# A change to a kernel

A Trainium2 kernel in Tile for eight cores. Each change is traced through the code before it is run; then its result is given, and at the end why.

## The inputs

From the reference program:

~~~python
D_MODEL = 1024
BATCH = 1
SEQ = 1024
DEPTH = 1
GRID_W = 64
CTX_LEN = 256
NA_HEADS = 8
NA_DH = 64
NA_W = NA_HEADS * NA_DH
NA_KH = 8
NA_KW = 16
GDN_HEADS = 4
GDN_DK = 128
GDN_DV = 128
GDN_W = GDN_HEADS * GDN_DV
GDN_QKV_W = 2 * GDN_HEADS * GDN_DK + GDN_W
GDN_CHUNK = 64
CONV_K = 5
ROPE_AXIS_DIM = GDN_DK // 2
ROPE_BASE = 10000.0
EPS = 1e-6
MIX_W = NA_W + GDN_W
IN_WIDTHS = (NA_W, NA_W, NA_W, NA_W, GDN_QKV_W, GDN_W, 2 * GDN_HEADS, 2 * GDN_HEADS)
IN_DIM = sum(IN_WIDTHS)
IN_SPLITS = tuple(int(s) for s in np.cumsum(IN_WIDTHS)[:-1])
kernel_name = 'hybrid_natten_gdn_diffusion_block'
_drawn_inputs = setup_float32
def setup_float32(seed: int = 0) -> dict:
    key = jax.random.key(0)
    ks = jax.random.split(key, 16)
    f32 = jnp.float32
    nrm = lambda kk, shape, s: jax.random.normal(kk, shape, f32) * s
    x = nrm(ks[0], (BATCH, SEQ, D_MODEL), 1.0)
    c = nrm(ks[1], (BATCH, D_MODEL), 1.0)
    ctx = nrm(ks[2], (BATCH, CTX_LEN, D_MODEL), 1.0)
    c_ctx = nrm(ks[3], (D_MODEL,), 1.0)
    w_ada = nrm(ks[4], (DEPTH, D_MODEL, 3 * D_MODEL), 0.5 * D_MODEL ** -0.5)
    b_ada = nrm(ks[5], (DEPTH, 3 * D_MODEL), 0.01)
    g_pre = 1.0 + nrm(ks[6], (DEPTH, D_MODEL), 0.02)
    g_post = 1.0 + nrm(ks[7], (DEPTH, D_MODEL), 0.02)
    w_in = nrm(ks[8], (DEPTH, D_MODEL, IN_DIM), D_MODEL ** -0.5)
    conv_w = nrm(ks[9], (DEPTH, CONV_K, GDN_QKV_W), CONV_K ** -0.5)
    rpb = nrm(ks[10], (DEPTH, NA_HEADS, 2 * NA_KH - 1, 2 * NA_KW - 1), 0.1)
    A_log = jnp.log(jax.random.uniform(ks[11], (DEPTH, 2, GDN_HEADS), f32, 1.0, 16.0))
    dt = jnp.exp(jax.random.uniform(ks[12], (DEPTH, 2, GDN_HEADS), f32,
                                    math.log(1e-3), math.log(1e-1)))
    dt_bias = dt + jnp.log(-jnp.expm1(-dt))
    gdn_norm_w = 1.0 + nrm(ks[13], (DEPTH, GDN_DV), 0.02)
    w_out = nrm(ks[14], (DEPTH, MIX_W, D_MODEL), MIX_W ** -0.5)
    return {'x': x, 'c': c, 'ctx': ctx, 'c_ctx': c_ctx, 'w_ada': w_ada, 'b_ada': b_ada,
            'g_pre': g_pre, 'g_post': g_post, 'w_in': w_in, 'conv_w': conv_w, 'rpb': rpb,
            'A_log': A_log, 'dt_bias': dt_bias, 'gdn_norm_w': gdn_norm_w, 'w_out': w_out}
def setup_float32(seed=0):
    import zlib
    import numpy as np
    out = dict(_drawn_inputs(seed))
    spreads = {}
    factors = {'b_ada': 4.821, 'g_pre': 6.551, 'g_post': 8.0, 'rpb': 8.0, 'gdn_norm_w': 8.0}
    for name, (base, spread) in spreads.items():
        noise = np.random.default_rng([zlib.crc32(name.encode()), seed]).standard_normal(out[name].shape)
        drawn = base * np.exp(spread * noise) if base else spread * noise
        out[name] = jnp.asarray(drawn.astype(out[name].dtype))
    for name, factor in factors.items():
        out[name] = (out[name] * factor).astype(out[name].dtype)
    return out
def setup_inputs():
    return {k: jnp.asarray(v).astype(jnp.bfloat16) for k, v in setup_float32(0).items()}
~~~

## The kernel

This version passes the check below. Parts that the changes do not touch are left out, as marked.

~~~python
import numpy as np
import ml_dtypes
from concourse import mybir
import concourse.bass as bass
from concourse.libnrt import get_dma_mask_from_physical, logical_to_physical_core_id
from concourse.kernels.custom_comms.mesh import (
    tile_mesh_allgather_device,
    tile_mesh_alltoall_device,
)
AF = mybir.ActivationFunctionType
ALU = mybir.AluOpType
AX = mybir.AxisListType
BF = mybir.dt.bfloat16
HF = mybir.dt.float16
F32 = mybir.dt.float32
NEG = -1.0e30
G8 = [list(range(8))]
KSET = [(0, 4), (0, 4), (0, 5), (1, 6), (2, 7), (3, 8), (4, 8), (4, 8)]
LEVELS = [1, 2, 4, 8, 16, 32, 64]
def input_shard_spec():
    a8 = ("core_a", "core_b", "hbm")
    return {"w_ada": (None, None, a8), "x": (None, a8, None), "ctx": (None, a8, None)}
def _bf(a):
    return np.ascontiguousarray(np.asarray(a, np.float32).astype(ml_dtypes.bfloat16))
def _hf(a):
    return np.ascontiguousarray(np.asarray(a, np.float32).astype(np.float16))
def _mkap(ap, dims):
    from concourse.ap import AP
    return AP(tensor=ap.tensor, offset=ap.offset, ap=dims)
def _peers(arm):
    base = arm.logical - arm.logical % 8
    def to(r):
        ph = logical_to_physical_core_id(base + r, arm.node_id_4)
        return ph % 8, get_dma_mask_from_physical(int(arm) % 128, ph)
    return arm.logical % 8, to
def _arrivals(arm):
    base = arm.logical - arm.logical % 8
    me = int(arm) % 128
    return sum(bin(get_dma_mask_from_physical(logical_to_physical_core_id(base + q, arm.node_id_4), me)).count("1") for q in range(8))
def _tables():
# ... lines 41 to 53 left out
    C = np.concatenate([np.cos(ar), np.cos(ar), np.cos(ac), np.cos(ac)], 1)
    S = np.concatenate([-np.sin(ar), np.sin(ar), -np.sin(ac), np.sin(ac)], 1)
# ... lines 56 to 69 left out
    lm = np.zeros((128, 7, 64), np.float32)
    for l, b in enumerate(LEVELS):
        nb = np.arange(64) // b
        lm[:, l, :] = -1.0 * ((j[:, None] // b) == (2 * nb[None, :] + 1))
# ... lines 74 to 80 left out
    for bi, (dl, mk) in enumerate(deltas):
# ... lines 82 to 88 left out
        nm[:, bi, :] = np.where(ok, 0.0, -NEG)
    t["nmask"] = _bf(nm)
    return t
def kernel(tc, ins, outs):
    nc = tc.nc
    out = outs[0]
    T = _tables()
    D = {k: nc.inline_tensor(v, name="tb_" + k) for k, v in T.items()}
    sy = nc.sync
    from contextlib import ExitStack
    with ExitStack() as es:
# ... lines 100 to 102 left out
        dp = es.enter_context(tc.tile_pool(name="dp", bufs=1, space=bass.MemoryType.DRAM))
        tmp = es.enter_context(tc.sbuf_pool(name="tmp", bufs=1))
        def bank(dt=F32, name="b"):
            return ps.tile([128, 512 if dt == F32 else 1024], dt, name=name, tag="b")
        def t_(shape, dt=HF, name=None, tag=None):
            return sb.tile(shape, dt, name=name, tag=tag or name)
# ... lines 109 to 132 left out
        ch = t_([128, 704], name="ch")
        ident, rev = ch[:, 0:128], ch[:, 128:256]
        lmask = ch[:, 256:704].rearrange("p (l c) -> p l c", l=7)
        pid = sy.partition_id()
# ... lines 137 to 151 left out
        def ldg(s):
            sy.dma_start(out=wg[:, :, s, :], in_=wv[:, :, bass.ds(hd * 128 + (2048 + 512 * s), 128)])
# ... lines 154 to 172 left out
        scr = dp.tile([1, 640], BF, name="scr")
        Brev = t_([128, 14, 64], BF, name="Brev")
        sel = t_([42, 1280], name="sel")
        nmask = t_([128, 12, 128], BF, name="nmask")
        def warm(n, rhs):
            wm = bank(F32, "wm")
            w = rhs.shape[-1]
            for _ in range(n):
                last = nc.tensor.matmul(wm[:, 0:w], identb, rhs, start=True, stop=True)
            return last
# ... lines 183 to 187 left out
        def pt_(shape, name, dt=F32):
            return sb.tile(shape, dt, name=name)
        junk = tmp.tile([128, 1024], BF, name="junk", tag="junk", bufs=2)
        junk2 = tmp.tile([128, 1024], BF, name="junkb", tag="junk", bufs=2)
# ... lines 192 to 196 left out
        def rstd(r_, c_, n_):
            nc.vector.tensor_tensor(out=r_[:], in0=ss[0:n_, c_:c_ + 1], in1=ss[0:n_, c_ + 1:c_ + 2], op=ALU.add)
            nc.vector.tensor_scalar(out=r_[:], in0=r_[:], scalar1=1.0 / 1024, scalar2=1e-6, op0=ALU.mult, op1=ALU.add)
            return nc.gpsimd.tensor_tensor(out=r_[:], in0=r_[:], in1=nhalf[0:n_, 0:1], op=ALU.pow)
# ... lines 201 to 210 left out
        pX = [ps2.tile([128, 1024], F32, name=f"pX{i}", tag="na") for i in range(2)]
        def px_(k):
            return pX[k // 2 % 2][:, (k // 4 * 2 + k % 2) * 128:(k // 4 * 2 + k % 2) * 128 + 128]
# ... lines 214 to 223 left out
        def send_h(cc, h):
            return cc.remote_dma_broadcast_einops(hT[h][:].rearrange("p r k c -> p r (k c)"), hs[h][:].rearrange("p k c -> p (k c)"),
                                                  remote_sem=cc.sems[h], repeat="R p f -> S p R f")
# ... lines 227 to 251 left out
        ldg(2)
        Xm = [t_([128, 7, 5, 128], name=f"Xm{g}") for g in range(2)]
        wtm = t_([128, 8, 208], BF, name="wtm")
        sy.dma_start(out=alog[:, 0:1], in_=ins["A_log"][0].rearrange("d h -> (d h)")[bass.ds(dr * 4 + hd, 1)].partition_broadcast(128))
# ... lines 256 to 289 left out
        nc.vector.tensor_tensor(out=madd[:], in0=mall[:].rearrange("p r (j v) -> p (r j) v", v=2),
                                in1=pvs[:, 16:40].unsqueeze(2).to_broadcast([128, 24, 2]), op=ALU.add)
        Gm = t_([128, 8, 2], F32, name="Gm")
        nc.vector.scalar_tensor_tensor(out=Gm[:], in0=madd[:, 8:16, :], scalar=1.0, in1=pvs[:, 40:48].unsqueeze(2).to_broadcast([128, 8, 2]),
                                       op0=ALU.add, op1=ALU.mult)
        shb = t_([128, 8], name="shb")
        nc.vector.tensor_copy(out=shb[:], in_=madd[:, 0:8, 0])
        wgs = t_([128, 8, 3, 128], name="wgs")
        def scaled(dst, src, k, eng):
            if eng == "v":
                return nc.vector.tensor_scalar(out=dst, in0=src, scalar1=Gm[:, k, 0:1], scalar2=None, op0=ALU.mult)
            if eng == "p":
                return nc.gpsimd.tensor_scalar(out=dst, in0=src, scalar1=Gm[:, k, 0:1], scalar2=None, op0=ALU.mult)
            return nc.scalar.activation(out=dst, in_=src, func=AF.Identity, scale=Gm[:, k, 0:1])
        for k in range(8):
            scaled(wgs[:, k, 0:2], wg[:, k, 0:2], k, "vva"[k % 3])
        hct = t_([128, 8, 32], F32, name="hct")
        nc.vector.tensor_tensor(out=hct[:], in0=pC[:, 0:256].rearrange("p (k c) -> p k c", k=8), in1=Gm[:, :, 1:2].to_broadcast([128, 8, 32]), op=ALU.mult)
        hsd = nc.vector.tensor_tensor(out=hsc[:], in0=hct[:], in1=madd[:, 0:8, 1:2].to_broadcast([128, 8, 32]), op=ALU.add)
        with tc.issue_after(rscp.ins):
            for g in range(2):
                xmz = nc.gpsimd.memset(Xm[g][:, 0], 0.0)
        with tc.issue_after(xmz.ins):
            incs += [send_h(cc, h) for h in (1, 2, 3)]
# ... lines 314 to 324 left out
        with tc.issue_after(trig.ins):
            nc.gpsimd.memset(ch[0:1, 0:1], 0.0)
            nc.gpsimd.memset(wtm[0:1, :, 192:193], 0.0)
            for w_ in (ropet, wtm, wqk, tri, gnw, wout, nmask, sel):
                nc.gpsimd.memset(w_[(slice(0, 1),) + (slice(None),) + (slice(0, 1),) * (len(w_.shape) - 2)], 0.0)
            nc.gpsimd.dma_start(out=scr[:, :], in_=zpad[:])
# ... lines 331 to 344 left out
        def rev_rp(aft):
            with tc.issue_after(aft.ins):
                nc.gpsimd.tensor_copy(out=rp[:, 1, :], in_=_mkap(rv, [list(rv.ap[0]), [-1, 31]]))
        sy.dma_start(out=sel[:], in_=D["sel"][:, :])
        sy.dma_start(out=nmask[:], in_=D["nmask"][:, :, :])
        wd = t_([128, 15, 128], name="wd")
        es2 = ExitStack()
# ... lines 352 to 369 left out
        DT = [t_([128, 5, 128], name=f"DT{g}") for g in range(2)]
        lm5 = t_([128, 7, 5, 64], name="lm5")
        offd = t_([128, 128], name="offd")
        AU = [t_([128, 5, 128], name=f"AU{g}") for g in range(2)]
        def inits(aft):
            with tc.issue_after(aft.ins):
                for g in range(2):
                    nc.gpsimd.tensor_copy(out=Dm[g][:], in_=ident.unsqueeze(1).to_broadcast([128, 5, 128]))
                    nc.gpsimd.tensor_copy(out=DT[g][:], in_=ident.unsqueeze(1).to_broadcast([128, 5, 128]))
                for g in range(2):
                    pass
                nc.gpsimd.tensor_scalar(out=offd[:], in0=ident, scalar1=-1.0, scalar2=1.0, op0=ALU.mult, op1=ALU.add)
                for l in range(7):
                    nc.gpsimd.tensor_copy(out=lm5[:, l], in_=lmask[:, l:l + 1, :].to_broadcast([128, 5, 64]))
        O = t_([128, 14, 128], name="O")
        R = t_([128, 14, 128], name="R")
        OFF = (0, 4, 9)
        def chunk(s, n, d):
            if n < 2:
                return (O, R)[n][:, OFF[s] + 4, :]
            a = (n - 2) % 4
            return (O if n < 6 else R)[:, bass.ds(d * (3 - 2 * a) + a + OFF[s], 1), :].rearrange("p a b -> p (a b)")
        def QN(n, d):
            return chunk(0, n, d)
        ec = [0]
        def evac(out, in_):
            if ec[0] % 2 == 0:
                nc.scalar.copy(out=out, in_=in_)
            else:
                nc.vector.tensor_copy(out=out, in_=in_)
            ec[0] += 1
        def hx(k, lo, n):
            return hT[k // 2][:, lo:lo + n, k % 2, :]
        pbs = pt_([128, 3, 4], "pbs")
        def shift_rows(dst, w_, n):
            for k in range(8):
                nc.tensor.matmul(dst, w_(k), shb[:, k:k + 1].to_broadcast([128, n]), start=k == 0, stop=k == 7)
        def proj_own():
            pb = bank(F32, "pb")
            pj = {s: bank(F32, f"pj{s}") for s in (1, 0, 2)}
            for s in range(2):
                shift_rows(pb[:, 4 * s:4 * s + 4], lambda k: wg[:, k, s, :], 4)
            warm(2, cb[:])
            pjl = [None]
            def pj_(k, sl):
                for s in sl:
                    pjl[0] = nc.tensor.matmul(pj[s][:].rearrange("p (a b) -> p a b", b=128), wgs[:, k, s, :], hT[k // 2][:, bass.ds(dr_t * 4, 4), k % 2, :], start=k == 0, stop=k == 7)
            for k in range(2):
                pj_(k, (1, 0))
            with tc.issue_after(pjl[0].ins):
                shift_rows(pb[:, 8:12], lambda k: wg[:, k, 2, :], 4)
            for k in range(2):
                pj_(k, (2,))
# ... lines 423 to 433 left out
        def proj_c():
            pj = bank(F32, "pj")
            for s in (1, 2):
                for k in range(8):
                    nc.tensor.matmul(pj[:, (s - 1) * 132:s * 132], wg[:, k, s, :], hc[:, k, bass.ds(dr_t * 128, 132)], start=k == 0, stop=k == 7)
            return nc.vector.tensor_copy(out=rawc[:], in_=pj[:, 0:264].rearrange("p (s c) -> p s c", s=2))
        def conv(s):
            pc = bank(F32, "pc")
            for a in (1, 2, 0, 3):
                for tap in range(5):
                    nc.tensor.matmul(pc[:, a * 128:(a + 1) * 128], rawx[:, s, a * 128 + tap:a * 128 + tap + 128], wd[:, s * 5 + tap, :], start=tap == 0, stop=tap == 4)
            nc.scalar.activation(out=O[:, OFF[s]:OFF[s] + 4, :], in_=pc[:].rearrange("p (a b) -> p a b", b=128), func=AF.Silu)
        def conv_c():
            pc = bank(F32, "pcc")
            for s in (1, 2):
                for tap in range(5):
                    nc.tensor.matmul(pc[:, (s - 1) * 128:s * 128], rawc[:, s - 1, tap:tap + 128], wd[:, s * 5 + tap, :], start=tap == 0, stop=tap == 4)
            return nc.scalar.activation(out=O[:, 8:14:5, :], in_=pc[:, 0:256].rearrange("p (a b) -> p a b", b=128), func=AF.Silu)
        Bq = t_([128, 12, 128], BF, name="Bq")
        def Bn(h):
            d0, n = ((0, 4), (4, 3), (1, 5))[h]
            v = Brev[:, 2 * d0, 63:64]
            return _mkap(v, [list(v.ap[0]), [128, n], [64, 2], [-1, 64]])
        zs = t_([128, 8, 128], name="zs")
        def tokproj(n):
            pz = bank(F32, "pz")
            w = 64 if n < 2 else 192
            pzv = pz[:, 0:2 * w].rearrange("p (a c) -> p a c", a=2)
            for a in range(2):
                for k in range(8):
                    h = hc[:, k, a * 128 + 2:a * 128 + 130] if n < 2 else hT[k // 2][:, n + a - 2, k % 2, :]
                    nc.tensor.matmul(pz[:, a * w:(a + 1) * w], h, wtm[:, k, 0:w], start=k == 0, stop=k == 7)
            if n >= 2:
                zt = tmp.tile([128, 2, 128], F32, name="zt", tag="zt", bufs=1)
                nc.scalar.activation(out=zt[:], in_=pzv[:, :, 64:192], func=AF.Tanh, scale=0.5)
                nc.vector.scalar_tensor_tensor(out=zs[:, n - 2:n, :], in0=zt[:], scalar=1.0, in1=pzv[:, :, 64:192], op0=ALU.add, op1=ALU.mult)
            nc.vector.tensor_scalar(out=Vaug[:, n:n + 2, :], in0=pzv[:, :, 0:64], scalar1=0.5, scalar2=None, op0=ALU.mult)
        def baproj():
# ... lines 472 to 476 left out
            pb = bank(F32, "pba")
            def part(lo, hi):
                for n in range(lo, hi):
                    for k in range(8):
                        h = hc[:, k, 128 * n + 2:128 * n + 130] if n < 2 else hT[k // 2][:, n - 2, k % 2, :]
                        nc.tensor.matmul(pb[:, 2 * n:2 * n + 2], h, wba[:, k, :], start=k == 0, stop=k == 7)
# ... lines 483 to 487 left out
            nc.vector.tensor_copy(out=bsel[:], in_=pb[:, 0:20].rearrange("p (n c) -> p c n", c=2))
            for lo, hi in ((0, 2), (2, 10)):
                v = bsel[:, 0:1, hi - 1:hi]
                back = _mkap(v, [list(v.ap[0]), [10, 2], [-1, hi - lo]])
                nc.vector.tensor_tensor(out=bdif[:, :, lo:hi], in0=back, in1=bsel[:, :, lo:hi], op=ALU.subtract)
            nc.vector.scalar_tensor_tensor(out=bsel[:], in0=bdif[:], scalar=dirf[:, 128:129], in1=bsel[:], op0=ALU.mult, op1=ALU.add)
            yield bsel[:].rearrange("p c n -> p (c n)")
        sk = [t_([128, 4], F32, name=f"sk{i}") for i in range(3)]
        def sumsq(src, dst, n, mul):
            for a in range(n):
                jk = tmp.tile([128, 128], HF, name="jk", tag="jk", bufs=2)
                nc.scalar.activation(out=jk[:], in_=src[:, a, :], func=AF.Square, accum_out=dst[:, a:a + 1])
            nc.vector.tensor_scalar(out=dst[:, 0:n], in0=dst[:, 0:n], scalar1=mul, scalar2=mul * 1e-6, op0=ALU.mult, op1=ALU.add)
            return nc.gpsimd.tensor_tensor(out=dst[:, 0:n], in0=dst[:, 0:n], in1=nhalf[:, 0:n], op=ALU.pow)
        def l2n(src, dst, n):
            for a in range(n):
                li = nc.vector.tensor_scalar(out=src[:, a, :], in0=src[:, a, :], scalar1=dst[:, a:a + 1], scalar2=None, op0=ALU.mult)
            return li
        def do_rope(xv):
            r1_ = tmp.tile([128, 4, 128], HF, name="r1_", tag="r1_", bufs=2)
            r2_ = tmp.tile([128, 4, 128], HF, name="r2_", tag="r2_", bufs=2)
            nc.vector.tensor_tensor(out=r1_[:], in0=xv, in1=rope[:, 0, :, :], op=ALU.mult)
            xw = xv.rearrange("p a (x h d) -> p (a x) h d", x=2, h=2)
            sw = rope[:, 1, :, :].rearrange("p a (x h d) -> p (a x) h d", x=2, h=2)
            rw = r2_[:].rearrange("p a (x h d) -> p (a x) h d", x=2, h=2)
            for h in range(2):
                nc.vector.tensor_tensor(out=rw[:, :, h, :], in0=xw[:, :, 1 - h, :], in1=sw[:, :, h, :], op=ALU.mult)
            nc.vector.tensor_tensor(out=xv, in0=r1_[:], in1=r2_[:], op=ALU.add)
# ... lines 516 to 518 left out
        npj = {}
        def na_proj(g, part=None):
            n = 512 if g < 2 else 256
            if part != 1:
                npj[g] = bank(F32, "pj")
            pj = npj[g]
            for k in range(8) if part is None else range(4 * part, 4 * part + 4):
                if g < 2:
                    napl[0] = nc.tensor.matmul(pj[:].rearrange("p (a b) -> p a b", b=128), wqk[:, k, :], hx(k, 4 * g, 4), start=k == 0, stop=k == 7)
                else:
                    nc.tensor.matmul(pj[:, 0:256], wqk[:, k, :], hc[:, k, 2:258], start=k == 0, stop=k == 7)
            if part == 0:
                return
            if g < 2:
                nc.scalar.mul(out=qa[:, g * 512:g * 512 + n], in_=pj[0:64, 0:n], mul=-0.125)
            nc.vector.tensor_copy(out=ka[:, g * 512:g * 512 + n], in_=pj[64:128, 0:n])
        pjl_ = proj_own()
        ph = bank(F32, "ph")
        esp = ExitStack()
        esp.enter_context(tc.issue_after(pjl_.ins))
        for s in range(3):
            for k in range(8):
                e = hT[k // 2][:, 3, k % 2, 126:128]
                e = _mkap(e, [list(e.ap[0]), [256 - 126, 2], [1, 2]])
                nc.tensor.matmul(ph[:, 4 * s:4 * s + 4].rearrange("p (a b) -> p a b", a=2), wgs[:, k, s, :], e, start=k == 0, stop=k == 7)
        esp.close()
        phv = pt_([128, 3, 4], "phv")
        nc.vector.tensor_tensor(out=phv[:], in0=ph[:, 0:12].rearrange("p (s t) -> p s t", t=4), in1=pbs[:], op=ALU.add)
        nc.vector.tensor_scalar(out=rawx[:, :, 0:2], in0=phv[:, :, 0:2], scalar1=dirf[:, 128:129], scalar2=None, op0=ALU.mult)
        rwi = nc.vector.tensor_scalar(out=rawx[:, :, 514:516], in0=phv[:, :, 2:4], scalar1=dirf[:, 129:130], scalar2=None, op0=ALU.mult)
        with tc.issue_after(rwi.ins):
            nc.vector.tensor_copy(out=hc[:, :, 2:258].rearrange("p k (s c) -> p s k c", c=32), in_=hTc[:])
        for k in range(8):
            hk = hT[k // 2][:, :, k % 2, :]
            e = "vvvapppp"[k]
            if e == "v":
                with tc.issue_after(rwi.ins):
                    nc.vector.tensor_scalar(out=hk, in0=hk, scalar1=Gm[:, k, 0:1], scalar2=madd[:, k, 0:1], op0=ALU.mult, op1=ALU.add)
            elif e == "p":
                hkp = nc.gpsimd.tensor_scalar(out=hk, in0=hk, scalar1=Gm[:, k, 0:1], scalar2=madd[:, k, 0:1], op0=ALU.mult, op1=ALU.add)
            else:
                nc.scalar.activation(out=hk, in_=hk, func=AF.Identity, scale=Gm[:, k, 0:1], bias=madd[:, k, 0:1])
        rev_rp(hkp)
        sy.dma_start(out=scr[0, 48:48 + 465].rearrange("(a b) -> a b", b=31), in_=rp[:, 1, :])
        for a2 in range(2):
            src = _mkap(scr[0, 31 * (1 - a2):31 * (1 - a2) + 1], [[1, 64], [31, 14], [1, 64]])
            sy.dma_start(out=Brev[a2 * 64:(a2 + 1) * 64, :, :], in_=src)
        sy.dma_start(out=wout[:], in_=ins["w_out"][0].rearrange("(k p) n -> p k n", p=128))
        kqT = t_([128, 10, 2, 128], name="kqT", tag="wgs")
        kvp = t_([128, 10, 2, 128], name="kvp")
        kp, vp = kvp[:, :, 0, :], kvp[:, :, 1, :]
        def pqpp(lo, aft=None, cp=None):
            pq = bank(F32, "pq")
            w = 2 if lo else 1
            for n in (lo, lo + 1):
                c = (n - lo) * w * 128
                nc.tensor.matmul(pq[:, c:c + 128], chunk(1, n, dr_t), perm[:], start=True, stop=True)
                if lo:
                    nc.tensor.matmul(pq[:, c + 128:c + 256], chunk(0, n, dr_t), perm[:], start=True, stop=True)
            def ev():
                (nc.scalar.copy if lo >= 6 else nc.vector.tensor_copy)(out=kqT[:, lo:lo + 2, 0:w, :], in_=pq[:, 0:w * 256].rearrange("p (a w b) -> p a w b", a=2, w=w))
            if aft is not None:
                with tc.issue_after(aft.ins):
                    ev()
            else:
                ev()
            pp_ = bank(F32, "pp")
            for n in (lo, lo + 1):
                c = (n - lo) * 256
                nc.tensor.matmul(pp_[:, c:c + 128], perm[:], chunk(1, n, dr_t), start=True, stop=True)
                nc.tensor.matmul(pp_[:, c + 128:c + 256], perm[:], chunk(2, n, dr_t), start=True, stop=True)
            (cp or nc.scalar.copy)(out=kvp[:, lo:lo + 2], in_=pp_[:].rearrange("p (a w b) -> p a w b", a=2, w=2))
        bap = baproj()
        next(bap)
        conv(1)
        conv(0)
        conv(2)
        rci = proj_c()
        sumsq(O[:, 4:8], sk[1], 4, 1.0)
        do_rope(O[:, 4:8])
        with tc.issue_after(rci.ins):
            l2n(O[:, 4:8], sk[1], 4)
        sumsq(O[:, 0:4], sk[0], 4, 128.0)
        do_rope(O[:, 0:4])
        l2i = l2n(O[:, 0:4], sk[0], 4)
        next(bap)
        bsel = next(bap)
        csil = conv_c()
        ptrig = sumsq(O[:, 8:9], sk[2], 1, 1.0)
        l2n(O[:, 8:9], sk[2], 1)
        with tc.collective(replica_groups=G8, sems=1, stream="pair", shared_outs=[R[:]]) as cc:
            for arm in tc.SwitchCoreId([mybir.EngineType.Pool], n=512):
                r, to = _peers(arm)
                pp, mm = to(r ^ 1)
                cc.remote_dma(R[:], O[:], remote_sem=cc.sems[0], pid=pp, routing_id=arm.pa.rid, dma_engine_mask=mm)
                cc.wait_inc(cc.sems[0], bin(mm).count("1"), acquire=[R[:]])
        inits(ptrig)
        with tc.issue_after(ptrig.ins):
            for h, (lo, hi) in enumerate(((0, 4), (4, 7), (7, 12))):
                nc.gpsimd.tensor_tensor(out=Bq[:, lo:hi, :].rearrange("p d (b c) -> p d b c", b=2), in0=nmask[:, lo:hi, :].rearrange("p d (b c) -> p d b c", b=2), in1=Bn(h), op=ALU.subtract)
            for g, l in ((0, 1), (0, 2), (0, 3), (0, 4), (0, 5), (0, 6), (1, 1), (1, 2), (1, 3), (1, 4), (1, 5), (1, 6)):
                nc.gpsimd.tensor_copy(out=Xm[g][:, l], in_=ident.unsqueeze(1).to_broadcast([128, 5, 128]))
        tokproj(2)
        gps = bank(F32, "gps")
        nc.tensor.matmul(gps[:, 0:20], permf, bsel, start=True, stop=True)
        beta = pt_([128, 10], "beta")
        with tc.issue_after(csil.ins):
            bi = nc.scalar.activation(out=beta[:], in_=gps[:, 0:10], func=AF.Tanh, scale=0.5)
        nc.vector.tensor_scalar(out=beta[:], in0=beta[:], scalar1=0.5, scalar2=0.5, op0=ALU.mult, op1=ALU.add)
        sp = pt_([128, 10], "sp")
        with tc.issue_after(bi.ins):
            spi = nc.scalar.activation(out=sp[:], in_=gps[:, 10:20], func=AF.Softplus, bias=al[:, 1:2])
        dume = pt_([128, 1], "dume")
        with tc.issue_after(spi.ins):
            nc.scalar.activation(out=dume[:], in_=epsc[:], func=AF.Exp)
        for c_ in (0, 32):
            ggi = nc.vector.tensor_scalar(out=gg2[:, c_:c_ + 10], in0=sp[:], scalar1=eA[:, 0:1], scalar2=-1.0, op0=ALU.mult, op1=ALU.mult)
        gg = gg2[:, 0:10]
        tokproj(4)
        pqpp(2, cp=nc.vector.tensor_copy)
        AQ = t_([128, 10, 2, 128], name="AQ", tag="AQ")
        dec = t_([128, 10, 128], name="dec", tag="xx0")
        def mk_AQ(n):
            pk = bank(F32, "pkk")
            w = 2 if n >= 2 else 1
            nc.tensor.matmul(pk[:, 0:w * 128], kqT[:, n, 0, :], kqT[:, n, 0:w, :].rearrange("p a b -> p (a b)"), start=True, stop=True)
            nc.vector.scalar_tensor_tensor(out=AQ[:, n, 0:w, :], in0=pk[:, 0:w * 128].rearrange("p (a b) -> p a b", b=128), scalar=beta[:, n:n + 1],
                                           in1=dec[:, n:n + 1, :].to_broadcast([128, w, 128]), op0=ALU.mult, op1=ALU.mult)
        qkT = AQ[:, :, 1, :]
        bkd = t_([128, 10, 128], name="bkd", tag="xx4")
        nkg = t_([128, 10, 128], name="nkg", tag="xx5")
        qd = t_([128, 10, 128], name="qd", tag="xx7")
        ani = t_([128, 8, 128], name="ani")
        agi = t_([128, 8, 128], name="agi", tag="agi")
        nm = pt_([128, 8], "nm")
        nmc = pt_([128, 8], "nmc")
        rcp = pt_([128, 8], "rcp")
        sums = pt_([128, 8], "sums")
        def na_geo(i):
            j0, j1 = KSET[i]
            nk = j1 - j0
            b0 = (j0 - i + 3) if i in (0, 1, 6, 7) else 7 + (j0 - i + 2)
            return j0, nk, b0, nk * 128 + 256
        Ps, PTs = {}, {}
        def na_S(i):
            j0, nk, b0, W = na_geo(i)
            pS = ps2.tile([128, 1024], F32, name="pSc", tag="na")
            qi = qa[:, i * 128:(i + 1) * 128]
            with tc.issue_after(nas[0].ins):
                nc.tensor.matmul(pS[:, nk * 128:W], qi, ka[:, 1024:1280], start=True, stop=True)
            nc.tensor.matmul(pS[:, 0:512], qi, ka[:, j0 * 128:j0 * 128 + 512], start=True, stop=True)
            if nk == 5:
                nc.tensor.matmul(pS[:, 512:640], qi, ka[:, j0 * 128 + 512:j0 * 128 + 640], start=True, stop=True)
            nc.vector.tensor_reduce(out=nmc[:, i:i + 1], in_=pS[:, nk * 128:W], axis=AX.X, op=ALU.min)
            nc.vector.tensor_tensor_reduce(out=pS[:, 0:nk * 128], in0=pS[:, 0:nk * 128], in1=Bq[:, b0:b0 + nk, :].rearrange("p a b -> p (a b)"),
                                           scale=1.0, scalar=nmc[:, i:i + 1], op0=ALU.add, op1=ALU.min, accum_out=nm[:, i:i + 1])
            P = tmp.tile([128, 896], HF, name="P", tag="P", bufs=2)
            nc.scalar.activation(out=P[:, 0:W], in_=pS[:, 0:W], func=AF.Exp, scale=-1.0, bias=nm[:, i:i + 1], accum_out=sums[:, i:i + 1])
            Ps[i] = P
        def na_T(i):
            j0, nk, b0, W = na_geo(i)
            pT = bank(HF, "pTt")
            for a in range(nk + 2):
                nc.tensor.transpose(pT[:, a * 128:(a + 1) * 128], Ps[i][:, a * 128:(a + 1) * 128], ident)
            PT = tmp.tile([128, 896], HF, name="PT", tag="PT", bufs=2)
            nc.scalar.copy(out=PT[:, 0:W], in_=pT[:, 0:W])
            PTs[i] = PT
        def na_O(i):
            j0, nk, b0, W = na_geo(i)
            PT = PTs[i]
            pO = bank(F32, "pO")
            vch = [j0 + a + 2 for a in range(nk)] + [0, 1]
            for a, vc in enumerate(vch):
                nc.tensor.matmul(pO[:, 0:64], PT[:, a * 128:(a + 1) * 128], Vaug[:, vc, :], start=a == 0, stop=a == nk + 1)
            nc.vector.reciprocal(out=rcp[:, i:i + 1], in_=sums[:, i:i + 1])
            nc.vector.scalar_tensor_tensor(out=ani[:, i:i + 1, 0:64], in0=pO[:, 0:64].unsqueeze(1), scalar=rcp[:, i:i + 1], in1=zs[:, i:i + 1, 0:64], op0=ALU.mult, op1=ALU.mult)
        def half(ap, b, par):
            return ap.rearrange("p (n t b) -> p t n b", t=2, b=b)[:, par]
        def halves(ap, b, par):
            return ap.rearrange("p a (n t b) -> p t (a n) b", t=2, b=b)[:, par]
        xml = [None]
        def unit(g):
            eng = nc.gpsimd if g else nc.vector
            with ExitStack() as e2:
                if not g:
                    e2.enter_context(tc.issue_after(xml[0].ins))
                eng.tensor_tensor(out=AU[g][:], in0=AQ[:, g * 5:g * 5 + 5, 0, :], in1=offd[:].unsqueeze(1).to_broadcast([128, 5, 128]), op=ALU.mult)
                return eng.tensor_tensor(out=AU[g][:], in0=AU[g][:], in1=ident.unsqueeze(1).to_broadcast([128, 5, 128]), op=ALU.add)
        def inv_X(l, b, g):
            px = bank(F32, "px")
            for a in range(5):
                nas[0] = nc.tensor.matmul(px[:, a * 64:(a + 1) * 64].rearrange("p (n b) -> p n b", b=b), AU[g][:, a, :] if l else AQ[:, g * 5 + a, 0, :], half(Dm[g][:, a, :], b, 0), start=True, stop=True)
            xml[0] = nc.vector.tensor_tensor(out=halves(Xm[g][:, l], b, 0), in0=px[:, 0:320].rearrange("p (n b) -> p n b", b=b),
                                    in1=lm5[:, l].rearrange("p a (n b) -> p (a n) b", b=b), op=ALU.mult)
        def inv_D(l, b, g):
            pd = bank(F32, "pdd")
            if l == 0:
                nc.tensor.matmul(pd[:, 0:320].rearrange("p (n b) -> p n b", b=b), ident, halves(Dm[g][:], b, 0), start=True, stop=False)
            for a in range(5):
                o = pd[:, a * 64:(a + 1) * 64].rearrange("p (n b) -> p n b", b=b)
                nc.tensor.matmul(o, DT[g][:, a, :], half(Xm[g][:, l, a, :], b, 0), start=l > 0, stop=l > 0 or a == 4)
            (nc.vector.tensor_copy if g and l == 6 else nc.scalar.copy)(out=halves(Dm[g][:], b, 0), in_=pd[:, 0:320].rearrange("p (n b) -> p n b", b=b))
            if l < 6:
                pe = bank(F32, "pe")
                if l == 0:
                    nc.tensor.matmul(pe[:, 0:320].rearrange("p (n b) -> p n b", b=b), ident, halves(DT[g][:], b, 1), start=True, stop=False)
                for a in range(5):
                    o = pe[:, a * 64:(a + 1) * 64].rearrange("p (n b) -> p n b", b=b)
                    nc.tensor.matmul(o, Xm[g][:, l, a, :], half(DT[g][:, a, :], b, 1), start=l > 0, stop=l > 0 or a == 4)
                if g:
                    nc.scalar.copy(out=halves(DT[g][:], b, 1), in_=pe[:, 0:320].rearrange("p (n b) -> p n b", b=b))
                else:
                    nc.vector.tensor_copy(out=halves(DT[g][:], b, 1), in_=pe[:, 0:320].rearrange("p (n b) -> p n b", b=b))
        Yt = t_([128, 10, 128], name="Yt", tag="wd")
        ZT = t_([128, 10, 128], name="ZT", tag="rawx")
        Mt = t_([128, 10, 128], name="Mt", tag="wada")
        QT = t_([128, 10, 128], name="QT")
        def yz1(lo, hi):
            p1 = bank(F32, "p1")
            for n in range(lo, hi):
                nc.tensor.matmul(p1[:, (n - lo) * 128:(n - lo + 1) * 128], Dm[n // 5][:, n % 5, :], bkd[:, n, :], start=True, stop=True)
            nc.scalar.copy(out=Yt[:, lo:hi, :], in_=v5(p1, 0, hi - lo))
            lx = max(lo, 2)
            if lx < hi:
                p3 = bank(F32, "p3")
                for n in range(lx, hi):
                    nc.tensor.matmul(p3[:, (n - lx) * 128:(n - lx + 1) * 128], Dm[n // 5][:, n % 5, :], qkT[:, n, :], start=True, stop=True)
                nc.vector.tensor_copy(out=ZT[:, lx:hi, :], in_=v5(p3, 0, hi - lx))
        def yz2(lo, hi):
            p2 = bank(F32, "p2")
            for n in range(lo, hi):
                nc.tensor.matmul(p2[:, (n - lo) * 128:(n - lo + 1) * 128], nkg[:, n, :], Yt[:, n, :], start=True, stop=True)
            nc.scalar.copy(out=Mt[:, lo:hi, :], in_=v5(p2, 0, hi - lo))
            lx = max(lo, 2)
            if lx < hi:
                p4 = bank(F32, "p4")
                for n in range(lx, hi):
                    o = p4[:, (n - lx) * 128:(n - lx + 1) * 128]
                    nc.tensor.matmul(o, nkg[:, n, :], ZT[:, n, :], start=True, stop=False)
                    nc.tensor.matmul(o, qd[:, n, :], perm[:], start=False, stop=True)
                (nc.scalar.copy if lo >= 5 else nc.vector.tensor_copy)(out=QT[:, lx:hi, :], in_=v5(p4, 0, hi - lx))
        St = [t_([128, 128], name=f"St{n}") for n in range(10)]
        def scan(n):
            if n < 9:
                pS = bank(F32, "pS")
                nc.tensor.matmul(pS[:, 0:128], Yt[:, n, :], vp[:, n, :], start=True, stop=n == 0)
                if n:
                    nc.tensor.matmul(pS[:, 0:128], Mt[:, n, :], St[n][:], start=False, stop=True)
                    nc.vector.scalar_tensor_tensor(out=St[n + 1][:], in0=St[n][:], scalar=gl[:, n:n + 1], in1=pS[:, 0:128], op0=ALU.mult, op1=ALU.add)
                else:
                    nc.vector.tensor_copy(out=St[n + 1][:], in_=pS[:, 0:128])
            if n >= 2:
                po = bank(F32, "po")
                nc.tensor.matmul(po[:, 0:128], ZT[:, n, :], vp[:, n, :], start=True, stop=False)
                sl = nc.tensor.matmul(po[:, 0:128], QT[:, n, :], St[n][:], start=False, stop=True)
                nc.scalar.copy(out=agi[:, bass.ds(dr_a * (7 - 2 * (n - 2)) + n - 2, 1), :], in_=po[:, 0:128].unsqueeze(1))
                return sl
        gp = bank(F32, "gp")
        nc.tensor.matmul(gp[0:42, 32:160], gg2[:], tri[:], start=True, stop=True)
        nc.tensor.matmul(gp[:, 0:10], tri[:], gg, start=True, stop=True)
        gpi2 = nc.tensor.matmul(gp[:, 16:26], ones_f[:], gg, start=True, stop=True)
        hl = t_([42, 128], name="hl")
        nc.vector.tensor_scalar(out=hl[:], in0=gp[0:42, 32:160], scalar1=1.0 / 16, scalar2=None, op0=ALU.mult)
        hli = nc.vector.scalar_tensor_tensor(out=hl[32:42, :], in0=gp[32:42, 32:160], scalar=1.0 / 16, in1=hl[32:42, :], op0=ALU.mult, op1=ALU.subtract)
        ngc = pt_([128, 10], "ngc")
        nc.vector.tensor_scalar(out=ngc[:], in0=gp[:, 0:10], scalar1=-1.0, scalar2=None, op0=ALU.mult)
        eg = pt_([128, 10], "eg")
        nc.scalar.activation(out=eg[:], in_=gp[:, 0:10], func=AF.Exp)
        gl = pt_([128, 10], "gl")
        nc.scalar.activation(out=gl[:], in_=gp[:, 16:26], func=AF.Exp)
        ek = pt_([128, 10], "ek")
        nc.vector.tensor_tensor(out=ek[:], in0=gp[:, 16:26], in1=ngc[:], op=ALU.add)
        nc.scalar.activation(out=ek[:], in_=ek[:], func=AF.Exp)
        kk2 = pt_([128, 10], "kk2")
        nc.vector.tensor_tensor(out=kk2[:], in0=ek[:], in1=beta[:], op=ALU.mult)
        kk3 = pt_([128, 10], "kk3")
        nc.vector.tensor_scalar(out=kk3[:], in0=eg[:], scalar1=-1.0, scalar2=None, op0=ALU.mult)
        def v5(p, lo, hi):
            return p[:, lo * 128:hi * 128].rearrange("p (a b) -> p a b", b=128)
        def mk_dec(lo, hi):
            pd = ps2.tile([128, 1024], F32, name="pd", tag="na")
            nc.tensor.matmul(v5(pd, 0, hi - lo), identb, negm.unsqueeze(1).to_broadcast([128, hi - lo, 128]), start=True, stop=False)
            for n in range(lo, hi):
                nc.tensor.matmul(pd[:, (n - lo) * 128:(n - lo + 1) * 128], sel[:, n * 128:(n + 1) * 128], hl[:], start=False, stop=n == hi - 1)
            for n in range(lo, hi):
                nc.scalar.activation(out=dec[:, n, :], in_=pd[:, (n - lo) * 128:(n - lo + 1) * 128], func=AF.Exp, bias=ngc[:, n:n + 1])
        nas = [gpi2]
        tokproj(6)
        mk_dec(0, 2)
        mk_dec(2, 5)
        pqpp(4)
        pqpp(0)
        egp = bank(F32, "egp")
        nc.tensor.matmul(egp[:, 0:10], permf, eg[:], start=True, stop=True)
        egn = pt_([128, 10], "egn")
        nc.vector.tensor_copy(out=egn[:], in_=egp[:, 0:10])
        def mk_bk(n):
            nc.gpsimd.tensor_scalar(out=bkd[:, n, :], in0=kp[:, n, :], scalar1=kk2[:, n:n + 1], scalar2=None, op0=ALU.mult)
            nc.gpsimd.tensor_scalar(out=nkg[:, n, :], in0=kp[:, n, :], scalar1=kk3[:, n:n + 1], scalar2=None, op0=ALU.mult)
        for n in range(5):
            mk_AQ(n)
        def second():
            for n in range(5, 10):
                mk_AQ(n)
            ui = unit(1)
            with tc.issue_after(ui.ins):
                for n in range(10):
                    mk_bk(n)
                nc.gpsimd.tensor_scalar(out=ani[:, :, 64:128], in0=zs[:, :, 64:128], scalar1=0.5, scalar2=None, op0=ALU.mult)
        def mk_qd():
            for n in range(2, 10):
                nc.gpsimd.tensor_scalar(out=qd[:, n, :], in0=QN(n, dr_p), scalar1=egn[:, n:n + 1], scalar2=None, op0=ALU.mult)
        fill = {0: (lambda: (tokproj(8), na_proj(2)), lambda: (na_proj(0), tokproj(0))),
                1: (lambda: (pqpp(6), pqpp(8)), lambda: (mk_dec(5, 7), mk_dec(7, 10), second(), na_S(0))),
                2: (lambda: na_S(1), lambda: (na_proj(1), na_T(0))),
                3: (lambda: na_S(2), lambda: (na_T(1), na_O(0), mk_qd())),
                4: (lambda: na_S(3), lambda: (na_T(2), na_O(1))),
                5: (lambda: na_S(4), lambda: (na_T(3), na_O(2))),
                6: (lambda: na_S(5), lambda: (na_T(4), na_O(3))),
                7: (lambda: (yz1(0, 3), yz1(3, 5), na_S(6)), lambda: (na_T(5), na_O(4), yz2(0, 3), yz2(3, 5))),
                8: (lambda: na_T(6), lambda: (yz1(5, 7), scan(0), na_S(7), na_O(5), scan(1), yz1(7, 10), scan(2), na_O(6), yz2(5, 7)))}
        for t in range(9):
            if t < 7:
                inv_X(t, LEVELS[t], 0)
            if t == 0:
                unit(0)
            if t >= 2:
                inv_X(t - 2, LEVELS[t - 2], 1)
            fill[t][0]()
            if t < 7:
                inv_D(t, LEVELS[t], 0)
            if t >= 2:
                inv_D(t - 2, LEVELS[t - 2], 1)
            fill[t][1]()
        scan(3)
        na_T(7)
        scan(4)
        yz2(7, 10)
        na_O(7)
        ano = t_([128, 8, 128], name="ano")
        tile_mesh_alltoall_device(tc, ano[:], ani[:], "R p S f -> S p R f", replica_groups=G8, stream="na")
        gz = t_([128, 4, 128], name="gz")
        nc.gpsimd.tensor_tensor(out=gz[:].rearrange("p h (t c) -> p h t c", t=2), in0=ano[:, :, 64:128].rearrange("p (h t) c -> p h t c", t=2),
                                in1=gnw[:].rearrange("p (t c) -> p t c", t=2).unsqueeze(1).to_broadcast([128, 4, 2, 64]), op=ALU.mult)
        mixT = t_([128, 4, 128], name="mixT", tag="PdX")
        mixG = [t_([128, 2, 128], name=f"mixG{i}") for i in range(2)]
        py = [ps2.tile([128, 1024], F32, name=f"py{i}", tag="na") for i in range(2)]
        def out_na(h, m):
            nc.tensor.matmul(py[h][:, 0:512], mixT[:, m, :], wout[:, m, h * 512:(h + 1) * 512], start=m == 0, stop=False)
        for n in range(5, 10):
            sci = scan(n)
        with tc.issue_after(sci.ins):
            pmx = bank(HF, "pmx")
            for m in range(4):
                nc.tensor.transpose(pmx[0:64, m * 128:(m + 1) * 128], ano[:, 2 * m, 0:64], ident[:])
                nc.tensor.transpose(pmx[64:128, m * 128:(m + 1) * 128], ano[:, 2 * m + 1, 0:64], ident[:])
        nc.vector.tensor_copy(out=mixT[:], in_=pmx[:, 0:512].rearrange("p (a b) -> p a b", b=128))
        for m in range(4):
            out_na(0, m)
        sq = pt_([128, 1], "sq")
        nc.scalar.activation(out=sq[:], in_=agi[:, 7, 0:1], func=AF.Square)
        nc.scalar.activation(out=sq[:], in_=sq[:], func=AF.Sqrt)
        gdg = t_([128, 8, 128], name="gdg")
        for k in range(8):
            nc.vector.tensor_scalar(out=gdg[:, k, :], in0=identb, scalar1=ggc[:, k:k + 1], scalar2=None, op0=ALU.mult)
        grow = t_([128, 1024], F32, name="grow")
        for h in range(2):
            pg = bank(F32, "pg")
            nc.tensor.matmul(pg[:, :], ones_b[:], gdg[:, 4 * h:4 * h + 4, :].rearrange("p a b -> p (a b)"), start=True, stop=True)
            nc.vector.tensor_copy(out=grow[:, h * 512:(h + 1) * 512], in_=pg[:, :])
        ago = t_([128, 8, 128], name="ago")
        tile_mesh_alltoall_device(tc, ago[:], agi[:], "R p S f -> S p R f", replica_groups=G8, stream="gdn")
        po = [bank(F32, f"pog{i}") for i in range(2)]
        for i in range(2):
            for h in (2 * i, 2 * i + 1):
                o = po[i][:, h % 2 * 128:h % 2 * 128 + 128]
                nc.tensor.matmul(o, ident[:], ago[:, 2 * h, :], start=True, stop=False)
                nc.tensor.matmul(o, rev[:], ago[:, 2 * h + 1, :], start=False, stop=True)
        for m in range(4):
            out_na(1, m)
        warm(3, wout[:, 0, 0:512])
        sso = [pt_([128, 2], f"sso{i}") for i in range(2)]
        rso = [pt_([128, 2], f"rso{i}") for i in range(2)]
        mg = [t_([128, 2, 128], name=f"mg{i}") for i in range(2)]
        dg = [t_([128, 2, 128], name=f"dg{i}") for i in range(2)]
        def gate(i):
            nc.vector.tensor_tensor(out=mg[i][:], in0=po[i][:, 0:256].rearrange("p (a b) -> p a b", b=128), in1=gz[:, 2 * i:2 * i + 2, :], op=ALU.mult)
        gate(1)
        for i in range(2):
            for h in range(2):
                jk = tmp.tile([128, 128], HF, name="jko", tag="jk", bufs=2)
                nc.scalar.activation(out=jk[:], in_=po[i][:, h * 128:(h + 1) * 128], func=AF.Square, accum_out=sso[i][:, h:h + 1])
            nc.scalar.activation(out=rso[i][:], in_=sso[i][:], func=AF.Sqrt, scale=1.0 / 128, bias=epsc[:, 0:1])
            if i == 0:
                gate(0)
            nc.vector.reciprocal(out=rso[i][:], in_=rso[i][:])
            for h in range(2):
                nc.vector.tensor_scalar(out=dg[i][:, h, :], in0=ident, scalar1=rso[i][:, h:h + 1], scalar2=None, op0=ALU.mult)
        for i in range(2):
            pmg = bank(F32, "pmg")
            for h in range(2):
                nc.tensor.matmul(pmg[:, h * 128:(h + 1) * 128], mg[i][:, h, :], dg[i][:, h, :], start=True, stop=True)
            if i:
                nc.vector.tensor_copy(out=mixG[1][:], in_=pmg[:, 0:256].rearrange("p (a b) -> p a b", b=128))
            else:
                nc.scalar.copy(out=mixG[0][:], in_=pmg[:, 0:256].rearrange("p (a b) -> p a b", b=128))
        ssy = pt_([128, 2], "ssy")
        for h in range(2):
            for m in range(4):
                nc.tensor.matmul(py[h][:, 0:512], mixG[m // 2][:, m % 2, :], wout[:, 4 + m, h * 512:(h + 1) * 512], start=False, stop=m == 3)
        for h in range(2):
            junk = tmp.tile([128, 1024], BF, name="junk3", tag="junk", bufs=2)
            nc.scalar.activation(out=junk[:, 0:512], in_=py[h][:, 0:512], func=AF.Square, accum_out=ssy[:, h:h + 1])
            if h == 0:
                b0 = pt_([128, 1], "b0")
                nc.vector.tensor_scalar(out=b0[:], in0=ssy[:, 0:1], scalar1=1.0 / 1024, scalar2=1e-6, op0=ALU.mult, op1=ALU.add)
        rsy = pt_([128, 1], "rsy")
        nc.scalar.activation(out=rsy[:], in_=ssy[:, 1:2], func=AF.Sqrt, scale=1.0 / 1024, bias=b0[:, 0:1])
        nc.vector.reciprocal(out=rsy[:], in_=rsy[:])
        NP = 4
        resb = [t_([128, 1024 // NP], BF, name=f"resb{c}") for c in range(NP)]
        fin = [t_([128, 8, 1024 // NP], BF, name=f"fin{c}", tag=f"hT{c}") for c in range(NP)]
        for c in range(NP):
            cs = slice(c * (1024 // NP), (c + 1) * (1024 // NP))
            res = tmp.tile([128, 1024 // NP], HF, name="res", tag="res", bufs=1)
# ... lines 944 to 958 left out
~~~

## The check

Each version is built for the chip and then run in the instruction-level simulator with its race detector on. The run must end, and the outputs must be finite and agree with the reference within bounds. A version can fail by a data race, a semaphore race, a deadlock, NaN or inf, wrong values, a read of memory that it has not written, or a refusal by the build. The simulator fills memory that was never written with NaN and refuses most reads of bytes that still belong to an earlier tile. Tile gives a tile its slot at its first write; tiles of one tag take their slots in the order in which the code first writes them, while other ready work may be reordered; a deadlock over slots is found when the kernel is built.

## Change 1, to the kernel above

~~~diff
--- before.py
+++ after.py
@@ -613,11 +613,18 @@
                 cc.remote_dma(R[:], O[:], remote_sem=cc.sems[0], pid=pp, routing_id=arm.pa.rid, dma_engine_mask=mm)
                 cc.wait_inc(cc.sems[0], bin(mm).count("1"), acquire=[R[:]])
         inits(ptrig)
+        def xmi(g, ls):
+            for l in ls:
+                xl = nc.gpsimd.tensor_copy(out=Xm[g][:, l], in_=ident.unsqueeze(1).to_broadcast([128, 5, 128]))
+            return xl
         with tc.issue_after(ptrig.ins):
+            xmi(0, (1,))
             for h, (lo, hi) in enumerate(((0, 4), (4, 7), (7, 12))):
-                nc.gpsimd.tensor_tensor(out=Bq[:, lo:hi, :].rearrange("p d (b c) -> p d b c", b=2), in0=nmask[:, lo:hi, :].rearrange("p d (b c) -> p d b c", b=2), in1=Bn(h), op=ALU.subtract)
-            for g, l in ((0, 1), (0, 2), (0, 3), (0, 4), (0, 5), (0, 6), (1, 1), (1, 2), (1, 3), (1, 4), (1, 5), (1, 6)):
-                nc.gpsimd.tensor_copy(out=Xm[g][:, l], in_=ident.unsqueeze(1).to_broadcast([128, 5, 128]))
+                bql = nc.gpsimd.tensor_tensor(out=Bq[:, lo:hi, :].rearrange("p d (b c) -> p d b c", b=2), in0=nmask[:, lo:hi, :].rearrange("p d (b c) -> p d b c", b=2), in1=Bn(h), op=ALU.subtract)
+        with tc.issue_after(bql.ins):
+            xmi(0, (2, 3))
+            xmi(1, (1,))
+            xml_ = xmi(0, (4,))
         tokproj(2)
         gps = bank(F32, "gps")
         nc.tensor.matmul(gps[:, 0:20], permf, bsel, start=True, stop=True)
@@ -820,40 +827,59 @@
         def second():
             for n in range(5, 10):
                 mk_AQ(n)
-            ui = unit(1)
+            with tc.issue_after(xml_.ins):
+                ui = unit(1)
             with tc.issue_after(ui.ins):
+                xmi(1, (2,))
+                xmi(0, (5,))
+                xmi(1, (3,))
+                xmi(0, (6,))
+                xmi(1, (4, 5, 6))
                 for n in range(10):
                     mk_bk(n)
-                nc.gpsimd.tensor_scalar(out=ani[:, :, 64:128], in0=zs[:, :, 64:128], scalar1=0.5, scalar2=None, op0=ALU.mult)
         def mk_qd():
             for n in range(2, 10):
                 nc.gpsimd.tensor_scalar(out=qd[:, n, :], in0=QN(n, dr_p), scalar1=egn[:, n:n + 1], scalar2=None, op0=ALU.mult)
-        fill = {0: (lambda: (tokproj(8), na_proj(2)), lambda: (na_proj(0), tokproj(0))),
-                1: (lambda: (pqpp(6), pqpp(8)), lambda: (mk_dec(5, 7), mk_dec(7, 10), second(), na_S(0))),
-                2: (lambda: na_S(1), lambda: (na_proj(1), na_T(0))),
-                3: (lambda: na_S(2), lambda: (na_T(1), na_O(0), mk_qd())),
-                4: (lambda: na_S(3), lambda: (na_T(2), na_O(1))),
-                5: (lambda: na_S(4), lambda: (na_T(3), na_O(2))),
-                6: (lambda: na_S(5), lambda: (na_T(4), na_O(3))),
-                7: (lambda: (yz1(0, 3), yz1(3, 5), na_S(6)), lambda: (na_T(5), na_O(4), yz2(0, 3), yz2(3, 5))),
-                8: (lambda: na_T(6), lambda: (yz1(5, 7), scan(0), na_S(7), na_O(5), scan(1), yz1(7, 10), scan(2), na_O(6), yz2(5, 7)))}
-        for t in range(9):
+        fill = {0: (lambda: (pqpp(6), pqpp(8)), lambda: (mk_dec(5, 7), mk_dec(7, 10), second())),
+                1: (lambda: na_proj(0), lambda: na_proj(2)),
+                2: (lambda: na_S(0), lambda: (tokproj(8), tokproj(0), gzc())),
+                3: (lambda: na_S(1), lambda: (na_proj(1), na_T(0), mk_qd())),
+                4: (lambda: na_S(2), lambda: (na_T(1), na_O(0))),
+                5: (lambda: na_S(3), lambda: (na_T(2), na_O(1))),
+                6: (lambda: na_S(4), lambda: (na_T(3), na_O(2))),
+                7: (lambda: (yz1(0, 3), yz1(3, 5), na_S(5)), lambda: (na_T(4), na_O(3), yz2(0, 3), yz2(3, 5)))}
+        def gzc():
+            nc.gpsimd.tensor_scalar(out=ani[:, :, 64:128], in0=zs[:, :, 64:128], scalar1=0.5, scalar2=None, op0=ALU.mult)
+        for t in range(8):
             if t < 7:
                 inv_X(t, LEVELS[t], 0)
             if t == 0:
                 unit(0)
-            if t >= 2:
-                inv_X(t - 2, LEVELS[t - 2], 1)
+            if t >= 1:
+                inv_X(t - 1, LEVELS[t - 1], 1)
             fill[t][0]()
             if t < 7:
                 inv_D(t, LEVELS[t], 0)
-            if t >= 2:
-                inv_D(t - 2, LEVELS[t - 2], 1)
+            if t >= 1:
+                inv_D(t - 1, LEVELS[t - 1], 1)
             fill[t][1]()
+        yz1(5, 7)
+        scan(0)
+        na_S(6)
+        na_T(5)
+        scan(1)
+        yz1(7, 10)
+        na_O(4)
+        scan(2)
+        na_O(5)
+        yz2(5, 7)
+        na_S(7)
+        na_T(6)
         scan(3)
         na_T(7)
         scan(4)
         yz2(7, 10)
+        na_O(6)
         na_O(7)
         ano = t_([128, 8, 128], name="ano")
         tile_mesh_alltoall_device(tc, ano[:], ani[:], "R p S f -> S p R f", replica_groups=G8, stream="na")
~~~

### Trace

1. Hunks in order.
 - Hunk 1: adds helper `xmi(g, ls)`; splits the twelve Pool copies of `ident` into `Xm[g][:, l]` (l = 1..6). Five stay here, around the three `Bq` subtractions. New edges go through `bql` and `xml_`. Tiles `Xm[0]`, `Xm[1]`, `Bq`.
 - Hunk 2, `second()`: `unit(1)` placed behind `xml_`; seven `xmi` copies follow `ui`, then `mk_bk`; the `ani[:, :, 64:128]` scaling leaves.
 - Hunk 2, `fill`: nine entries become eight. `pqpp(6)`, `pqpp(8)`, `mk_dec(5..10)` and `second()` go to t = 0; `na_proj(0)` and `na_proj(2)` to t = 1; `tokproj(8)`, `tokproj(0)`, `gzc()` to t = 2; `na_S`, `na_T`, `na_O` move one trip later. PSUM tags `b` and `na`; SBUF tags `P`, `PT` (bufs=2), `zt` (bufs=1).
 - Hunk 2, loop: `range(8)`, group 1 lags by one level instead of two.
 - Hunk 2, tail: last fill unrolled in another order with `na_S(6)`, `na_S(7)`, `na_T(5..7)`, `na_O(4..7)`.

2. Is every `Xm` slab initialised exactly once, before its half is overwritten? Group 0: l = 1, then 2 and 3, then 4, then in `second()` 5 and 6. Group 1: l = 1, then in `second()` 2, 3, and 4, 5, 6. That is six each; l = 0 keeps its `memset(Xm[g][:, 0], 0.0)`. `second()` runs in `fill[0][1]`. The first `inv_X` that touches a slab written there is `inv_X(2, 4, 1)` at t = 3, and for group 0 `inv_X(5, 32, 0)` at t = 5. Every init is therefore traced before the DVE write `halves(Xm[g][:, l], b, 0)`, so the write-after-write dependency has the right direction. The matmul in `inv_D` reads only `half(..., 0)`, or the whole slab as stationary operand, whose other half is the identity. All bytes are covered.

3. Do the new edges close a loop? `xmi(0, (1,))` and the `Bq` ops follow `ptrig` (Pool pow); the next four copies follow `bql`; `unit(1)` follows `xml_`; the rest follow `ui`. Every anchor is a Pool instruction traced earlier, and every follower is a Pool instruction. `unit(1)` needs `AQ` 5..9 from DVE, which needs `dec` from ACT and `pkk` from PE, and none of those needs an instruction traced after `ui`. DVE's `inv_X(1, 2, 0)` waits for `xmi(0, (1,))`, which was traced long before. All edges point backwards in program order.

4. Operands of the moved `second()`. `mk_AQ(n)` for n = 5..9 reads `kqT[:, n]`: n = 5 from `pqpp(4)` before the loop, n = 6, 7 from `pqpp(6)`, n = 8, 9 from `pqpp(8)`, both in `fill[0][0]`. It reads `dec[:, n]` from `mk_dec(5, 7)` and `mk_dec(7, 10)`, called just before `second()`. `mk_bk(0..9)` reads `kp`, filled by `pqpp` 0, 2, 4, 6, 8, and `kk2`, `kk3`, computed before the loop. Nothing is read ahead of its writer.

5. Loop trips.
 - t = 0: `inv_X(0, 1, 0)`, `unit(0)`, `inv_D(0, 1, 0)`. `unit(0)` uses `xml[0]`, set by that `inv_X`.
 - t = 1: `inv_X(1, 2, 0)` uses `AU[0]`; `inv_X(0, 1, 1)` uses `AQ[:, 5 + a, 0]`, made at t = 0.
 - t = 2: `inv_X(1, 2, 1)` uses `AU[1]` from `unit(1)` and `Dm[1]` after `inv_D(0, 1, 1)` at t = 1.
 - t = 6: group 0 at l = 6, group 1 at l = 5.
 - t = 7: `t < 7` is false, so only group 1 runs, at l = 6.
 Seven levels for each group. `fill` has keys 0..7, matching the range. `gzc` is defined after the dictionary, but the lambda looks it up at t = 2, by which time it exists.

6. Neighbourhood attention inputs. `na_S(0)` at t = 2 needs `qa[:, 0:128]`, `ka[:, 0:512]` and `ka[:, 1024:1280]`: `na_proj(0)` and `na_proj(2)` at t = 1. `na_S(1)` at t = 3, `KSET[1] = (0, 4)`, needs no more. `na_S(2)` at t = 4 has `KSET[2] = (0, 5)` and reads `ka[:, 512:640]`; `na_proj(1)` sits in `fill[3][1]`, one half trip earlier. `na_S(4)` needs `qa[:, 512:640]` from the same call. `na_O(0)` at t = 4 reads `Vaug` 0..5; chunks 0 and 1 come from `tokproj(0)` at t = 2, and 8, 9 from `tokproj(8)`. The tightest of these is `na_S(2)`, and it is ordered.

7. Slots of `P` (2). Could a third `P` be first written before the first one's reader is traced? P0 at t = 2, P1 at t = 3, `na_T(0)` at t = 3, P2 at t = 4; `na_T(1)` at t = 4, P3 at t = 5. Late: P5 at t = 7 after `na_T(3)`; `na_T(4)` in `fill[7][1]`; then tail P6, `na_T(5)`, P7, `na_T(6)`, `na_T(7)`. P6 takes P4's slot, freed; P7 takes P5's slot, freed by `na_T(5)`.

8. Slots of `PT` (2). PT0 at t = 3, PT1 at t = 4, then `na_O(0)`; PT2 at t = 5. At t = 7 PT4 needs `na_O(2)`, which was at t = 6, and `na_O(3)` follows. Tail: PT5 needs `na_O(3)`; `na_O(4)` and `na_O(5)` precede PT6 and PT7, which take the slots of 4 and 5. Then `na_O(6)`, `na_O(7)`. No tile waits on a later one.

9. PSUM. The `bufs` of tags `b` and `na` are set in left-out lines. In program order each moved function evacuates its banks before it returns. In the moved functions the `na` tiles are `pd` or `pSc`, each ended by its Exp, and `py` comes after `na_S(7)`. The Trainium skill's PSUM page says two engines on one bank and quadrant collide; the dependencies inside a tile and its release separate the engines here, since no tile is newly shared.

10. Tail of the recurrence. `yz1(0, 3)` and `yz1(3, 5)` at t = 7 need `Dm[0]` after l = 6, done at t = 6. `yz1(5, 7)` after the loop needs `Dm[1]` after `inv_D(6, 64, 1)` at t = 7. `yz2(0, 3)` at t = 7 needs `qd` from `mk_qd()` at t = 3. `scan(0)` reads `Yt` 0; `scan(1)` reads `Mt` 1; `scan(2)` reads `QT` 2 and `ZT` 2; `scan(3)` and `scan(4)` need `yz2(3, 5)`, t = 7; `scan(5)` and `scan(6)` need `yz2(5, 7)`, before `scan(3)`; `scan(7)` on need `yz2(7, 10)`. `St` indices advance 0..9 in order.

11. The moved `gzc()`: Pool reads `zs[:, :, 64:128]`, all eight rows. Rows come from `tokproj` 2, 4, 6 before the loop and `tokproj(8)` just ahead of it. It writes columns 64:128, while `na_O` writes 0:64, and the alltoall of `ani` is traced after both. Its operands are in SBUF, so Pool may touch them; the copies of `ident` likewise.

12. Weighing. No fault found on any trip; no new tile or semaphore appears. The riskiest new access is group 1 starting one trip earlier, `inv_X(0, 1, 1)` at t = 1 reading `AQ` 5..9; it is closed by `mk_AQ(n)` in `second()` at t = 0, fed by `pqpp(6)`, `pqpp(8)` in `fill[0][0]`. What remains is the unseen bank count under reordering. The forecast is a pass.

Verdict before the run: it passes the check (chance of passing: 90 in 100).

### Result

The version passed the check.

## Why change 1 passed

A near version read memory that it had not written, or went out of bounds:

~~~text
concourse.bass_interp.WorkerFailure: Worker process crashed during simulation: 1 (exit code 1), 3 (exit code 1), 4 (exit code 1), 5 (exit code 1), 7 (exit code 1), 8 (exit code 1)
Worker 1 raised RuntimeError: Attempt to read data for sbuf tensor zs_414 (id: 88) accessed memory that's partially uninitialized
(The other workers' errors are in this exception's `raised`, and on stderr.)
~~~

From that version to this one:

~~~diff
--- before.py
+++ after.py
@@ -838,5 +838,4 @@
                 for n in range(10):
                     mk_bk(n)
-                nc.gpsimd.tensor_scalar(out=ani[:, :, 64:128], in0=zs[:, :, 64:128], scalar1=0.5, scalar2=None, op0=ALU.mult)
         def mk_qd():
             for n in range(2, 10):
@@ -844,5 +843,5 @@
         fill = {0: (lambda: (pqpp(6), pqpp(8)), lambda: (mk_dec(5, 7), mk_dec(7, 10), second())),
                 1: (lambda: na_proj(0), lambda: na_proj(2)),
-                2: (lambda: na_S(0), lambda: (tokproj(8), tokproj(0))),
+                2: (lambda: na_S(0), lambda: (tokproj(8), tokproj(0), gzc())),
                 3: (lambda: na_S(1), lambda: (na_proj(1), na_T(0), mk_qd())),
                 4: (lambda: na_S(2), lambda: (na_T(1), na_O(0))),
@@ -850,4 +849,6 @@
                 6: (lambda: na_S(4), lambda: (na_T(3), na_O(2))),
                 7: (lambda: (yz1(0, 3), yz1(3, 5), na_S(5)), lambda: (na_T(4), na_O(3), yz2(0, 3), yz2(3, 5)))}
+        def gzc():
+            nc.gpsimd.tensor_scalar(out=ani[:, :, 64:128], in0=zs[:, :, 64:128], scalar1=0.5, scalar2=None, op0=ALU.mult)
         for t in range(8):
             if t < 7:
~~~

It holds because every row of `zs` is written before Pool reads it. `gzc()` reads `zs[:, :, 64:128]`, all eight rows. `tokproj(n)` writes `zs[:, n - 2:n, :]` for n >= 2: calls 2, 4 and 6, made before the loop, give rows 0 to 5, and `tokproj(8)` gives rows 6 and 7. The change moves `tokproj(8)` from t = 0 to t = 2, and the tuple `(tokproj(8), tokproj(0), gzc())` is evaluated left to right, so the reader is traced after the last writer.

The near version kept the scaling at the end of `second()`, called in the t = 0 entry, two trips before `tokproj(8)`. Rows 6 and 7 were still unwritten, which fits the message: `zs_414` is "partially uninitialized". The message does not name the reading instruction; the differing lines point to that scaling.

The deciding rule comes from the code's order together with the message: Tile derives dependencies from the accesses it has traced, so a read traced before its writer gets no wait on it. In the original kernel `tokproj(8)` stood in `fill[0][0]` and `second()` in `fill[1][1]`, which protected the same line. The pass is the simulator's; the chip was not run.

The trace in hindsight. The forecast was right. Step 11 decided it: all eight `zs` rows are counted, with `tokproj(8)` ahead of `gzc()`.

Step 10 is wrong in "`St` indices advance 0..9": `scan(0)` writes `St[1]` and nothing reads or writes `St[0]`, so 1..9 are used. Step 2 says of the slab "whose other half is the identity"; for l = 0 that half is 0.0 from the memset. Step 6 calls `na_S(2)` the tightest, but `na_S(0)` at t = 2 is no looser: it reads `ka[:, 1024:1280]` from `na_proj(2)` in `fill[1][1]`, also one half trip earlier. None of these changes the outcome.

Step 12 names "group 1 starting one trip earlier" as riskiest; the near version broke at the `zs` read instead.

Step 9 rested on left-out `bufs` of tags `b` and `na`. The pass settles that doubt for the build and simulator: no slot deadlock and no reported race.

To carry over. When a call that fills the last rows of a buffer is moved to a later loop trip, find each reader of the whole buffer and check that it is still traced after that call.
